# A change to a kernel

A Trainium2 kernel in Tile. Each change is traced through the code before it is run; then its result is given, and at the end why.

## The inputs

From the reference program:

~~~python
D_MODEL = 1024
BATCH = 1
SEQ = 256
DEPTH = 2
D_MIX = D_MODEL
GLA_HEADS = 4
GLA_DK = 64
GLA_DV = 128
GLA_QK = GLA_HEADS * GLA_DK
GLA_WIDTH = GLA_HEADS * GLA_DV
GLA_LOWRANK = 16
GLA_TAU = 16.0
GLA_CHUNK = 64
SSD_HEADS = 8
SSD_HEADDIM = 64
SSD_WIDTH = SSD_HEADS * SSD_HEADDIM
SSD_GROUPS = 2
SSD_STATE = 64
SSD_BC = SSD_GROUPS * SSD_STATE
SSD_CONV = 4
SSD_CONV_DIM = SSD_WIDTH + 2 * SSD_BC
SSD_CHUNK = 128
D_FF = 3584
N_EXPERTS = 8
TOP_K = 2
EPS = 1e-6
IN_SIZES = (GLA_QK, GLA_QK, GLA_WIDTH, GLA_WIDTH, GLA_LOWRANK,
            SSD_WIDTH, SSD_WIDTH, SSD_BC, SSD_BC, SSD_HEADS)
IN_SPLITS = [int(s) for s in np.cumsum(IN_SIZES)[:-1]]
D_IN_PROJ = int(sum(IN_SIZES))
kernel_name = "hybrid_gla_ssd_adaln_moe_trunk"
~~~

The reference program's inputs, by name, type and shape:

~~~text
x: float32 [1, 256, 1024]
c: float32 [1, 1024]
ada_w: float32 [2, 1024, 6144]
ada_b: float32 [2, 6144]
norm1_w: float32 [2, 1024]
w_in: float32 [2, 1024, 2840]
gla_a_w: float32 [2, 16, 256]
gla_a_b: float32 [2, 256]
gla_norm_w: float32 [2, 128]
conv_w: float32 [2, 4, 768]
conv_b: float32 [2, 768]
dt_bias: float32 [2, 8]
a_log: float32 [2, 8]
d_skip: float32 [2, 8]
ssd_norm_w: float32 [2, 512]
w_out: float32 [2, 1024, 1024]
norm2_w: float32 [2, 1024]
ffn_w_gate: float32 [1, 1024, 3584]
ffn_w_up: float32 [1, 1024, 3584]
ffn_w_down: float32 [1, 3584, 1024]
router_w: float32 [1, 1024, 8]
moe_w_gate: float32 [1, 8, 1024, 3584]
moe_w_up: float32 [1, 8, 1024, 3584]
moe_w_down: float32 [1, 8, 3584, 1024]
final_norm_w: float32 [1024]
~~~

## The kernel

This version passes the check below. Parts that the changes do not touch are left out, as marked.

~~~python
from collections import deque
from contextlib import ExitStack
import concourse.bass as bass
import concourse.tile as tile
from concourse import mybir
from concourse._compat import with_exitstack
F = mybir.dt.float32
R = mybir.dt.float32r
BF = mybir.dt.bfloat16
I32 = mybir.dt.int32
U32 = mybir.dt.uint32
AF = mybir.ActivationFunctionType
OP = mybir.AluOpType
AX = mybir.AxisListType
P = 128
# ... lines 16 to 18 left out
FF = 3584
FC = 512
NFC = FF // FC
NE = 8
# ... lines 23 to 29 left out
HALF = P // 2
# ... lines 31 to 43 left out
def trunk(ctx: ExitStack, tc: tile.TileContext, a: dict, out: bass.AP):
    nc = tc.nc
    pe, dve, act, pool, sp = nc.tensor, nc.vector, nc.scalar, nc.gpsimd, nc.sync
    const = ctx.enter_context(tc.tile_pool(name="const", bufs=1))
    wpool = ctx.enter_context(tc.tile_pool(name="wpool", bufs=NH))
    main = ctx.enter_context(tc.tile_pool(name="main", bufs=1))
# ... lines 50 to 52 left out
    def nm(s):
        uid[0] += 1
        return f"{s}_{uid[0]}"
    def ps_mm():
        return psum.tile([P, 512], F, name=nm("mm"), tag="mm", bufs=3)
    def ps_t():
        return psum.tile([P, 512], F, name=nm("pt"), tag="t", bufs=1)
# ... lines 60 to 71 left out
    debts, slots, inuse = deque(), deque(f"s{i}" for i in range(NH)), deque()
# ... lines 73 to 85 left out
        held = {taken[i] for i in raws}
# ... lines 87 to 97 left out
    def free_order(tags):
# ... lines 99 to 101 left out
        return sorted(tags, key=lambda g: last[g])
    def pump():
        n = len(raws)
        while n < len(extra) and state["dma"] < len(plan):
            i = state["dma"]
            kind, what, shape = plan[i]
            state["dma"] += 1
            if kind == "bar":
                continue
            if kind == "ada":
                l, j, k = what
                view = a["ada_w"][l, k * 256:(k + 1) * 256, j * D:(j + 1) * D].rearrange("(k p) n -> p k n", p=P)
            elif kind == "adah":
# ... lines 115 to 123 left out
            if i > 9 and late:
                late.popleft()()
# ... lines 126 to 131 left out
    def split_half(r, shape, i):
        n = shape[0] // 2
        src = r[:, i * n:(i + 1) * n]
# ... lines 135 to 143 left out
        act.activation(h, src, AF.Copy)
        dve.tensor_tensor(lo, src, h.bitcast(F), op=OP.subtract)
        return i * n, n, h, lo
    def split_whole(r, shape):
        n = shape[0] // 2
        (g0, h), (g1, lo) = slot(shape), slot(shape)
        act.activation(h, r, AF.Copy)
# ... lines 151 to 172 left out
    def fill(limit=99):
        while limit and (slots or state["spare"]) and state["next"] < len(plan):
            i = state["next"]
            kind, what, shape = plan[i]
            if kind == "bar":
# ... lines 178 to 181 left out
            if kind == "w":
# ... lines 183 to 201 left out
            elif kind == "ada" and state["debt"]:
                debts.append([what, i, 0])
                state["next"] += 1
                continue
            elif kind == "ada":
                ada_sum(*what, r)
            else:
                ada_half_sum(*what, r)
            state["next"] += 1
            used(i)
            pump()
    def lows(n=99):
        while put_off and n:
            n -= 1
            put_off.popleft()()
            put_off.popleft()()
    def pass_bar(limit=99):
        assert plan[state["next"]][0] == "bar"
        state["next"] += 1
        pump()
        fill(limit)
    def w_next():
        if state["lazy"] and not state["hold"]:
            fill()
        return ready.popleft()
    def w_done(more=True):
        slots.extend(inuse.popleft())
        if later:
            finalize()
        tick()
        if more and not state["lazy"] and not state["hold"]:
            fill()
    first = main.tile([P, 512], F, name="first", tag="rt", bufs=2)
    prow, brow, c_rows, jp = first[:102, 0:P], first[:96, P:256], first[:DK, 256:384], first[:, 384:512].bitcast(I32)
    sp.dma_start(c_rows, a["c"].rearrange("b (k p) -> (b k) p", p=P))
    x = main.tile([P, 2, D], F, name="x")
    pool.iota(jp, pattern=[[1, P]], base=0, channel_multiplier=-1)
    ident = const.tile([P, P], F, name="ident")
    dve.tensor_scalar(ident, jp, 0.0, None, op0=OP.is_equal)
    mhalf = const.tile([P, 8], F, name="mhalf")
    pool.memset(mhalf, -0.5)
    euler = const.tile([P, 2], F, name="euler")
    pool.memset(euler, 2.718281828459045)
    ones = const.tile([P, 1], F, name="ones")
    pool.memset(ones, 1.0)
    dtb = const.tile([P, 3, NL, 8], F, name="dtb")
    gaw = const.tile([P, NL, 256], F, name="gaw", tag="gaw")[:25]
    pool.memset(gaw, 0.0)
    rw = const.tile([P, DK, NE], F, name="rw")
    sw = const.tile([P, NL, DK, 24], F, name="sw", tag="sw")
    def load_x():
        for t in range(2):
            sp.dma_start(x[:, t, :], a["x"][0, t * P:(t + 1) * P, :])
    def small_loads():
        act.dma_start(brow, a["ada_b"].rearrange("l (s p) -> (l s) p", p=P))
        r0 = 0
        for name, n in (("norm1_w", 16), ("norm2_w", 16), ("gla_norm_w", 2), ("ssd_norm_w", 8), ("conv_b", 12)):
            act.dma_start(prow[r0:r0 + n, :], a[name].rearrange("l (k p) -> (l k) p", p=P))
            r0 += n
        act.dma_start(prow[r0:r0 + 48, :], a["conv_w"].rearrange("l w (k p) -> (l w k) p", p=P))
    small_loads()
    late = deque()
    def load_late(dst, src):
        late.append(lambda: sp.dma_start(dst, src))
    def load_sw(l):
        load_late(sw[:, l, :, 0:16], a["w_in"][l, :, 1536:1552].rearrange("(k p) n -> p k n", p=P))
        load_late(sw[:, l, :, 16:24], a["w_in"][l, :, 2832:2840].rearrange("(k p) n -> p k n", p=P))
    load_sw(0)
    for i, name in enumerate(("dt_bias", "a_log", "d_skip")):
        load_late(dtb[:, i], dram(a[name], 0, [[0, P], [8, NL], [1, 8]]))
    load_late(gaw[0:16], a["gla_a_w"].rearrange("l r d -> r l d"))
    load_late(gaw[24:25], a["gla_a_b"].rearrange("l (o d) -> o l d", o=1))
    load_sw(1)
    load_late(rw, a["router_w"][0].rearrange("(k p) e -> p k e", p=P))
    s_col = const.tile([P, DK], F, name="s_col")
    negA = const.tile([P, NL, 8], F, name="negA")
    pcol = const.tile([P, 102], F, name="pcol")
    bcol = const.tile([P, 2, 6, DK], F, name="bcol")
    mods = const.tile([P, NL, 6, DK], F, name="mods")
    msum = const.tile([P, NL, 6, DK], F, name="msum")
# ... lines 282 to 290 stand in the diff
    def pc(base, l, per, k):
        i = base + l * per + k
        return pcol[:, i:i + 1]
    def make_cols():
        p = ps_mm()
        pe.transpose(p[:, :102], prow, ident[:102, :102])
        pe.transpose(p[:, 128:224], brow, ident[:96, :96])
        act.activation(pcol, p[:, :102], AF.Copy)
        act.activation(bcol.rearrange("p l j k -> p (l j k)"), p[:, 128:224], AF.Copy)
    wide = {}
    accs = big("ada", [2, 2, 512])
    n_acc = [0]
    def ada_acc():
        n_acc[0] ^= 1
        return accs[:, n_acc[0]]
    def mult_add(acc, w, k):
        if k == 0:
            dve.tensor_scalar(acc, w, s_col[:, k:k + 1], None, op0=OP.mult)
        else:
            dve.scalar_tensor_tensor(acc, w, s_col[:, k:k + 1], acc, op0=OP.mult, op1=OP.add)
    def finalize():
        what = later.popleft()
        if what:
            ada_cols(*what)
            if what[2]:
                sums.popleft()
    def finalize_one():
        while later and not later[0]:
            later.popleft()
        if later:
            finalize()
    def ada_cols(l, j, hf):
        ks = slice(4 * hf, 4 * hf + 4)
        p = ps_t()
        for k in range(4):
            pe.transpose(p[:, k * P:(k + 1) * P], wide[l, j][:, hf, k * P:(k + 1) * P], ident)
        junk = main.tile([P, 512], F, name=nm("rt"), tag="rt", bufs=2)
        for k in range(4):
            act.activation(junk[:, k * P:(k + 1) * P], p[:, k * P:(k + 1) * P], AF.Copy,
                           accum_out=msum[:, l, j, 4 * hf + k:4 * hf + k + 1])
        dve.tensor_tensor(mods[:, l, j, ks], msum[:, l, j, ks], bcol[:, l, j, ks], op=OP.add)
    def ada_half_sum(l, j, hf, i, r):
        if (l, j) not in wide:
            wide[l, j] = ada_acc()
        for kk in range(4):
            mult_add(wide[l, j][:, hf], r[:, kk], 4 * i + kk)
    def ada_half_colsum(l, j, hf, p):
        for k in range(4):
            pe.matmul(p[:, k:k + 1], wide[l, j][:, hf, k * P:(k + 1) * P], ones, start=True, stop=True)
    def ada_half_cols(l, hf, p, mid=lambda: None):
        ks = slice(4 * hf, 4 * hf + 4)
        ada_half_colsum(l, 0, hf, p[:, 0:4])
        mid()
        dve.tensor_tensor(mods[:, l, 0:2, ks], p[:, 0:8].rearrange("p (j k) -> p j k", j=2), bcol[:, l, 0:2, ks],
                          op=OP.add)
    def ada_sum(l, j, i, r, kks=(0, 1)):
        if i == 0 and kks[0] == 0:
            ada_need(l, j - 2)
            wide[l, j] = ada_acc()
        acc = wide[l, j].rearrange("p h n -> p (h n)")
        for kk in kks:
            mult_add(acc, r[:, kk], 2 * i + kk)
        if i == 3 and kks[-1] == 1:
            sums.append(6 * l + j)
            later.extend([None] * 4 + [(l, j, 0), (l, j, 1)])
    def ada_need(l, j):
        while debts and 6 * debts[0][0][0] + debts[0][0][1] <= 6 * l + j:
            pay(1)
        while sums and sums[0] <= 6 * l + j:
            finalize()
    def mm3(ps, xh, xl, wh, wl, start, stop):
        pe.matmul(ps, xh, wh, start=start, stop=False)
        pe.matmul(ps, xl, wh, start=False, stop=False)
        pe.matmul(ps, xh, wl, start=False, stop=stop)
    def new_row():
        return main.tile([P, D], F, name=nm("row"), tag="row", bufs=1)
    def row_half(row, col, hf, p):
        for k in range(4):
            kk = hf * 4 + k
            pe.matmul(p[:, k * P:(k + 1) * P], col[:, kk:kk + 1].to_broadcast([P, P]), ident, start=True, stop=True)
        act.activation(row[:, hf * 512:(hf + 1) * 512], p, AF.Copy)
    def row_bcast(col):
        row = new_row()
        for hf in range(2):
            row_half(row, col, hf, ps_mm())
# ... lines 376 to 401 left out
    def scaled(eng, tmp, src, scale, shift):
        for k in range(len(scale)):
            if eng is act and shift is None:
                act.activation(tmp[:, k], src[:, k], AF.Copy, scale=scale[k])
            elif eng is act:
                act.activation(tmp[:, k], src[:, k], AF.Identity, scale=scale[k], bias=shift[k])
            elif shift is None:
                dve.tensor_scalar(tmp[:, k], src[:, k], scale[k], None, op0=OP.mult)
            else:
                dve.tensor_scalar(tmp[:, k], src[:, k], scale[k], shift[k], op0=OP.mult, op1=OP.add)
    def split_tmp(src, scale):
        return main.tile([P, len(scale), src.shape[-1]], F, name=nm("sct"), tag="rt", bufs=2)
    def split_cols(dst_h, dst_l, src, scale, shift=None, eng=dve):
        tmp = split_tmp(src, scale)
        scaled(act, tmp, src, scale, shift)
        (dve.tensor_copy if eng is dve else lambda o, i: act.activation(o, i, AF.Copy))(dst_h, tmp)
        dve.tensor_tensor(dst_l, tmp, dst_h.bitcast(F), op=OP.subtract)
    def split_pair(a0, a1, mid=None):
# ... lines 420 to 424 left out
        for i in range(2):
            act.activation((a0, a1)[i][0], tmps[i], AF.Copy)
# ... lines 427 to 430 left out
        h = main.tile([P, DK, 256], R, name=nm("hTh"), tag="hTh")
# ... lines 432 to 439 left out
    def transpose4(src, hf, p):
        for k in range(4):
            kk = 4 * hf + k
            pe.transpose(p[:, k * P:(k + 1) * P], src[:, kk * P:(kk + 1) * P], ident)
# ... lines 444 to 454 left out
    def down_part(ys, t, xT, part, first, last, hfs=(0, 1)):
        k, wh, wl = part
        for hf in hfs:
            hs = slice(hf * 512, (hf + 1) * 512)
            mm3(ys[t][hf], xT[0][:, k, halves_of(t)], xT[1][:, k, halves_of(t)], wh[:, 0, hs], wl[:, 0, hs],
# ... lines 460 to 467 left out
    def handoff(ys, row, xT, k0s, norm, t0_work):
# ... lines 469 to 475 left out
        for hf in range(2):
            for i, part in enumerate(parts):
                down_part(ys, 0, xT, part, False, i == 3, (hf,))
            finalize_one()
            residual(ys[0], row, 0, hf)
# ... lines 481 to 483 left out
        for i, part in enumerate(parts):
            down_part(ys, 1, xT, part, False, i == 3, (0,))
# ... lines 486 to 491 left out
        residual(ys[1], row, 1, 0)
        for i, part in enumerate(parts):
            down_part(ys, 1, xT, part, False, i == 3, (1,))
# ... lines 495 to 498 left out
            if i == 1:
                pv = [norm_T(0, 0, dg0, ps_t()), norm_T(0, 1, dg0, ps_mm())]
        hT = new_hT()
        norm_split(pv, hT, 0, ams, sh)
        residual(ys[1], row, 1, 1)
# ... lines 504 to 514 left out
    am = const.tile([P, DK], F, name="am")
    rwa = const.tile([P, DK, NE], F, name="rwa")
    cst = const.tile([P, NE], F, name="cst")
    def router_consts():
        dve.scalar_tensor_tensor(am, mods[:, 1, 4], 1.0, pcol[:, 24:32], op0=OP.add, op1=OP.mult)
        dve.tensor_tensor(rwa, rw, am[:, :, None].to_broadcast([P, DK, NE]), op=OP.mult)
        p = ps_t()
# ... lines 522 to 526 left out
    def tok_part(ps, hT, t, part, base=0):
        k0, n, wh, wl = part
        for k in range(n):
            kk = base + k0 + k
            mm3(ps, hT[0][:, kk, halves_of(t)], hT[1][:, kk, halves_of(t)], wh[:, k], wl[:, k], kk == 0, kk == 7)
    def quarters(pss):
        return [p[:, h * 256:(h + 1) * 256] for p in pss for h in range(2)]
    def col_part(pss, hT, part, base=0, shared=False):
        k0, n, wh, wl = part
        for ct, ps in enumerate(pss):
            cs = slice(ct * P, (ct + 1) * P)
            for k in range(n):
                kk = base + k0 + k
                mm3(ps, wh[:, k, cs], wl[:, k, cs], hT[0][:, kk], hT[1][:, kk],
                    kk == 0 and not (shared and ct % 2), kk == 7 and not (shared and ct % 2 == 0))
    def first_t0(pss, held):
        def go(hT, mid):
            pss.extend([ps_mm(), ps_mm()])
# ... lines 545 to 561 left out
    def zeroed(mp):
# ... lines 563 to 569 left out
        pool.tensor_copy(alrT[0:1, 0:1], btri[0:1, 0:1])
# ... lines 571 to 577 left out
    def mixer(l, mp, zs, hT, pz, held):
        swh = mp.tile([P, DK, 24], R, name=nm("swh"), tag="swh")
        swl = mp.tile([P, DK, 24], R, name=nm("swl"), tag="swl")
        def small_split():
            act.activation(swh, sw[:, l], AF.Copy)
# ... lines 583 to 598 left out
        def x_done():
            for j in range(2):
                act.activation(xin[:, 2 * j:2 * j + 2, 3:259], px[j].rearrange("p (c t) -> p c t", c=2), AF.Copy)
        px, pq = None, []
        if l == 0:
# ... lines 604 to 611 left out
            def norm_half(i, pv):
                am = norm_cols(0, 0, 1, i)
                args = []
                for j in range(2):
                    k0 = 4 * i + 2 * j
                    args.append((hT[0][:, k0:k0 + 2], hT[1][:, k0:k0 + 2], pv[j],
# ... lines 618 to 621 left out
                split_pair(*args)
# ... lines 623 to 631 left out
            pc_ = ps_t()
# ... lines 633 to 635 left out
            pz.extend([ps_mm(), ps_mm()])
# ... lines 637 to 643 left out
            pc_ = ps_t()
            ada_half_colsum(0, 1, 1, pc_[:, 4:8])
            shared_part(pq, 0)
            pv = [norm_x(1, 0, ps_mm())]
            ada_half_cols(0, 1, pc_)
            pv.append(norm_x(1, 1, ps_t()))
# ... lines 650 to 658 left out
        psw = ps_t()
# ... lines 660 to 662 left out
        for t in range(2):
            act.activation(sz[:, t], pz[t], AF.Silu)
# ... lines 665 to 667 left out
        def delta():
            p = ps_t()
# ... lines 670 to 688 left out
        act.activation(xin[:, 4:6, 3:259], pbc.rearrange("p (c t) -> p c t", c=2), AF.Copy)
# ... lines 690 to 698 left out
        act.activation(xc[:, 0:4], xc[:, 0:4], AF.Silu)
        act.activation(xc[:, 4:6], xc[:, 4:6], AF.Silu)
# ... lines 701 to 703 left out
        pl = ps_t()
# ... lines 705 to 719 left out
        for j in range(2):
            act.activation(qkT[:, 2 * j:2 * j + 2].rearrange("p c t -> p (c t)"), pq[j], AF.Copy)
# ... lines 722 to 725 left out
        def x_tok(t, p):
            for ct in range(4):
                pe.transpose(p[:, ct * P:(ct + 1) * P], xc[:, ct, halves_of(t)], ident)
            act.activation(xtok[:, t], p, AF.Copy)
# ... lines 730 to 732 left out
        def v_part(ps, base):
            part = w_next()
            for t in range(2):
                tok_part(ps[t], hT, t, part, base)
            w_done()
        ees = []
        def decay(t, pcb):
            pcb = [q.rearrange("p (h i) -> p h i", h=4) for q in pcb]
            for h in range(8):
                pe.matmul(pcb[h // 4][:, h % 4], dta[:, t, h:h + 1].to_broadcast([P, P]), tri, start=True, stop=True)
            if t == 0:
                both = big("q4", [2, 8, P])
                ees.extend((both[:, 0], both[:, 1]))
# ... lines 746 to 754 left out
        def masked(t):
            gm = mp.tile([P, 2, P], F, name=nm("gm"), tag="gm", bufs=1)
            dve.tensor_tensor(gm, pGv[:, t], tri[:, None, :].to_broadcast([P, 2, P]), op=OP.mult)
# ... lines 758 to 761 left out
        pv = [ps_mm(), ps_mm()]
# ... lines 763 to 769 left out
        pb = ps_mm()
        pbv = pb.rearrange("p (d t) -> p d t", d=2)
        for dt_ in range(2):
            for t in range(2):
                pe.matmul(pbv[:, dt_, halves_of(t)], la[:, t, halves_of(dt_)], btri, start=True, stop=True)
        pcum = ps_t()
        pe.matmul(pcum[:, :16], tri, dta.rearrange("p t h -> p (t h)"), start=True, stop=True)
        x_tok(1, xp[1])
        blast = mp.tile([P, 2, 4], F, name=nm("bl"), tag="bl")
        act.activation(blast, pbv[:, :, 63::64], AF.Copy)
        cum = mp.tile([P, 2, 8], F, name=nm("cum"), tag="cum")
        act.activation(cum, pcum[:, :16].rearrange("p (t h) -> p t h", t=2), AF.Copy)
# ... lines 782 to 817 left out
        pG = ps_mm()
# ... lines 819 to 824 left out
        for t in range(2):
            act.activation(v[:, t], pv[t], AF.Copy)
        point(l, 4)
        pg = [ps_mm(), ps_mm()]
        mg = big("xm", [2, D])
        def contrib(c, p):
# ... lines 831 to 833 left out
            for dt_ in range(2):
                for b in range(2):
                    ps_ = slice(b * 64, (b + 1) * 64)
                    src = p[ps_, dt_ * 256 + b * P:dt_ * 256 + (b + 1) * P]
                    dst = s_pad[c][ps_, 2 * dt_ + b, :]
                    if c == 0:
                        dve.tensor_copy(dst, src)
                    else:
                        dve.scalar_tensor_tensor(dst, s_pad[c - 1][ps_, 2 * dt_ + b, :],
                                                 eb[ps_, dt_, c * 64 + 63:c * 64 + 64], src,
# ... lines 844 to 881 left out
        p = ps_t()
# ... lines 883 to 886 left out
        for c in range(3):
            o = (c % 2) * 64
            act.activation(ktt[o:o + 64, c, :], p[o:o + 64, (c // 2) * 256:(c // 2 + 1) * 256], AF.Copy)
# ... lines 890 to 892 left out
        p = ps_t()
# ... lines 894 to 903 left out
        pst = ps_t()
        pe.matmul(pst, btok, xdl, start=True, stop=True)
        for g in range(2):
            ps_ = slice(g * 64, (g + 1) * 64)
            act.activation(s_ssd[ps_, g * 256:(g + 1) * 256], pst[ps_, g * 256:(g + 1) * 256], AF.Copy)
# ... lines 909 to 916 left out
        pyi = ps_mm()
# ... lines 918 to 930 left out
        for t in range(2):
            act.activation(sg[:, t], pg[t], AF.Silu)
        point(l, 5)
        mT = new_hT()
        def merged_T(t, k0):
            ts_ = halves_of(t)
            cols = [pc(34, l, 4, k) if k0 else pc(32, l, 1, 0) for k in range(4)]
            split_cols(mT[0][:, k0:k0 + 4, ts_], mT[1][:, k0:k0 + 4, ts_], transpose4(mg[:, t], k0 // 4, ps_mm()),
# ... lines 939 to 946 left out
        py = [ps_pair(), ps_pair()]
# ... lines 948 to 958 left out
    def down(ys, c, ths, mid=None):
        for i in range(4):
            k, n, wh, wl = w_next()
            for t in range(len(ys)):
                down_part(ys, t, ths, (2 * (i // 2) + k, wh, wl), c == 0 and i == 0, False)
# ... lines 964 to 968 left out
    def new_th(fp, width, bufs=1):
        th = fp.tile([P, 4, width], R, name=nm("fth"), tag="fth", bufs=bufs)
        tl = fp.tile([P, 4, width], R, name=nm("ftl"), tag="ftl", bufs=bufs)
        return th, tl
    def halves_tiles():
        return (main.tile([P, 512], R, name=nm("yh"), tag="rt", bufs=2),
                main.tile([P, 640], R, name=nm("yl"), tag="xn", bufs=2)[:, :512])
    def transp(h, ths, t, ps=ps_t):
        pv = transpose4(h, 0, ps())
        act.activation(ths[0][:, :, halves_of(t)], pv, AF.Copy)
        dve.tensor_tensor(ths[1][:, :, halves_of(t)], pv, ths[0][:, :, halves_of(t)].bitcast(F), op=OP.subtract)
    def tok_product(hT, nt):
        pss = [ps_mm() for _ in range(nt)]
        for i in range(4):
            part = w_next()
            for t in range(nt):
                tok_part(pss[t], hT, t, part, 4 * (i // 2))
            w_done(i < 3)
        return pss
    def silu(fp, pss):
        s = fp.tile([P, len(pss), FC], F, name=nm("fsg"), tag="fsg", bufs=2)
        for i, p in enumerate(pss):
            act.activation(s[:, i], p, AF.Silu)
        fill()
        return s
    def gated(s, pss):
        for i, p in enumerate(pss):
            dve.tensor_tensor(s[:, i], p, s[:, i], op=OP.mult)
        fill()
    def dense(fp, hT, ys, first, at):
        def col_product():
            pss = [ps_mm(), ps_mm()]
            for i in range(4):
                col_part(quarters(pss), hT, w_next(), 4 * (i // 2), shared=True)
                w_done(i < 3)
            return pss
        pg, held = first
        first_rest(pg, held, hT)
        s0 = silu(fp, pg)
        gated(s0, tok_product(hT, 2))
        ths = None
        for c in range(1, NFC):
            s = silu(fp, col_product())
            at(c)
            if c == 1:
                ths = new_th(fp, 256, 2)
                for t in range(2):
                    transp(s0[:, t], ths, t, (ps_t, ps_mm)[t])
            gated(s, col_product())
            nxt = new_th(fp, 256, 2)
            sv = s.rearrange("p i (k t) -> p (i k) t", k=2)
            act.activation(nxt[0], sv, AF.Copy)
            dve.tensor_tensor(nxt[1], sv, nxt[0].bitcast(F), op=OP.subtract)
            down(ys, c - 1, ths)
            ths = nxt
        return ths
    def modal(narrow, body):
        if narrow is None:
            body(False)
        else:
            with tc.If(narrow == 1) as cmp:
                body(True)
            with cmp.Else():
                body(False)
    def mm_slots(dsts, nar):
        for ps, xs, wh, _, start, _ in dsts:
            if nar:
                pe.matmul(ps, xs[:, 0:HALF].rearrange("p s two -> p (s two)"), wh, start=start, stop=False)
            else:
                pe.matmul(ps, xs[:, :, 0], wh, start=start, stop=False)
                pe.matmul(ps, xs[:, :, 1], wh, start=False, stop=False)
        for ps, xs, _, wl, _, stop in dsts:
            both = xs[:, 0:HALF].rearrange("p s two -> p (s two)")
            pe.matmul(ps, both if nar else xs[:, :, 0], wl, start=False, stop=stop)
    def whole(more=True):
        parts = [w_next(), w_next()]
        def done():
            w_done(False)
            w_done(more)
        return parts, done
    def moe_order(experts):
        prev = None
        for e in experts:
            for c in range(NFC):
                for kind in "GU":
                    for i in range(2):
                        yield kind, e, c, i
                if prev:
                    for i in range(2):
                        yield ("D",) + prev + (i,)
                prev = (e, c)
# ... lines 1060 to 1073 stand in the diff
                if nar:
                    pe.matmul(p[:, ks], src[:, ks], fold, start=True, stop=True)
                else:
                    pe.transpose(p[:, ks], src[:, ks], ident)
            return p
        def blocks(t, nar):
# ... lines 1080 to 1109 stand in the diff
                ops[e] = operand(e)
            X, narrow, _ = ops[e]
            if kind in "GU" and not i:
                ps[(kind,) + key] = ps_mm()
            if (kind, c, i) == ("D", 0, 0):
                ys[e] = ps_pair()
            parts, done = whole()
            dsts = []
            for k0, m, wh, wl in parts:
                for k in range(m):
                    if kind in "GU":
                        kk = 4 * i + k0 + k
                        dsts.append((ps[(kind,) + key], X[:, kk], wh[:, k], wl[:, k], kk == 0, kk == 7))
                    elif kind == "L":
                        dsts.append((ys[e][i], th[key][:, k0 + k], wh[:, k], wl[:, k], False, k0 + k == 3))
                    else:
                        kk = 2 * i + k0 + k
                        for hf in range(2):
# ... lines 1128 to 1146 stand in the diff
                at(e, c, "GU".index(kind) * 2 + i, ys)
            elif kind == "D":
                e1, c1 = (e, c + 1) if c + 1 < NFC else (experts[experts.index(e) + 1], 0)
                at(e1, c1, 4 + i, ys)
            else:
                at(e, NFC, i, ys)
        assert not due
        return ys[experts[-1]]
    def glu_items(wg, wu, wd, each=None):
        def down(c):
            for i in range(2):
                f0 = c * FC + i * 256
                w_item(wd[f0:f0 + 256, :].rearrange("(k p) n -> p k n", p=P), [2, D])
                if each:
                    each()
        for c in range(NFC):
            for w in (wg, wu):
                for i in range(2):
                    w_item(w[i * 512:(i + 1) * 512, c * FC:(c + 1) * FC].rearrange("(k p) n -> p k n", p=P), [4, FC])
                    if each:
                        each()
            if c:
                down(c - 1)
        down(NFC - 1)
    def moe_items(experts, index=lambda e: e):
        wg, wu, wd = a["moe_w_gate"][0], a["moe_w_up"][0], a["moe_w_down"][0]
        def item(kind, e, c, i):
            f0 = c * FC
            if kind in "GU":
                w, r, n = wg if kind == "G" else wu, slice(i * 512, (i + 1) * 512), slice(f0, f0 + FC)
            elif kind == "D":
                w, r, n = wd, slice(f0 + i * 256, f0 + (i + 1) * 256), slice(0, D)
            else:
                w, r, n = wd, slice(f0, f0 + FC), slice(i * 512, (i + 1) * 512)
            def view():
                return w[bass.ds(index(e), 1), r, n].rearrange("o (k p) n -> p (o k) n", p=P)
            w_item(view, [2, D] if kind == "D" else [4, FC])
        for t in moe_order(experts):
            item(*t)
    def moe(mo, ys, row, mT):
        l = 1
        for tag in MOE_TAGS + MOE_SLOTS:
            pools[tag] = mo
        lg = mo.tile([P, 2, 8], F, name="lg")
        mx = mo.tile([P, 2, 8], F, name="mx")
        ix = mo.tile([P, 2, 8], U32, name="ix")
        ixf = mo.tile([P, 2, 8], F, name="ixf")
        oh = mo.tile([P, 2, 2, 8], F, name="oh")
        pr = mo.tile([P, 2, 2], F, name="pr")
# ... lines 1196 to 1203 stand in the diff
        strib = mo.tile([P, P], BF, name="strib")
        pool.tensor_tensor(strib, tri, ident, op=OP.subtract)
        onesb = mo.tile([P, P], BF, name="onesb")
# ... lines 1207 to 1215 stand in the diff
        dve.scalar_tensor_tensor(fold, fold, 1.0, pm2[:, 0], op0=OP.is_le, op1=OP.mult)
        few = mo.tile([P, NE], I32, name="few")
        turns = mo.tile([P, 4, 2], F, name="turns")
        pool.iota(turns[:, :, 0], pattern=[[1, 4]], base=0, channel_multiplier=0, allow_small_or_imprecise_dtypes=True)
        pool.iota(turns[:, :, 1], pattern=[[-1, 4]], base=7, channel_multiplier=0, allow_small_or_imprecise_dtypes=True)
        key = mo.tile([P, NE], F, name="key")
        pick = mo.tile([P, NE, NE], F, name="pick")
        info = mo.tile([P, 8, NE], F, name="info")
        order = mo.tile([P, 8, NE], F, name="order")
        ids = mo.tile([P, 2, NE], I32, name="ids")
        lend(*MOE_TAGS)
        xT = big("xm", [DK, 256])
        def stat_T(t, hf, p):
            pv = transpose4(x[:, t], hf, p)
            ks = slice(4 * hf, 4 * hf + 4)
            act.activation(xT[:, ks, halves_of(t)], pv, AF.Copy)
        def logits(t, p, hf):
            for kk in range(4 * hf, 4 * hf + 4):
                pe.matmul(p[:, 0:8], xT[:, kk, halves_of(t)], rwa[:, kk], start=kk == 0, stop=kk == 7)
        def choose(t, p, r):
            dve.scalar_tensor_tensor(lg[:, t], p[:, 0:8], r, cst, op0=OP.mult, op1=OP.add)
            dve.max(mx[:, t], lg[:, t])
            dve.max_index(ix[:, t], mx[:, t], lg[:, t])
            dve.tensor_copy(ixf[:, t], ix[:, t])
            dve.tensor_tensor(oh[:, t], iota_s[:, None, :8].to_broadcast([P, 2, 8]),
                              ixf[:, t, 0:2, None].to_broadcast([P, 2, 8]), op=OP.is_equal)
            dve.tensor_tensor(mb[:, t], oh[:, t, 0], oh[:, t, 1], op=OP.add)
        parts = last_parts((0, 2))
        state["hold"] = True
        sq0, fin0, _ = row_stats(0)
        sq1, fin1, _ = row_stats(1)
        for hf in range(2):
            for i, part in enumerate(parts):
                down_part(ys, 0, mT, part, False, i == 3, (hf,))
            residual(ys[0], row, 0, hf)
            sq0(hf)
        r0 = fin0()
        for i, part in enumerate(parts):
            down_part(ys, 1, mT, part, False, i == 3, (0,))
        residual(ys[1], row, 1, 0)
        sq1(0)
        pl = [ps_mm(), ps_mm()]
        for i, part in enumerate(parts):
            down_part(ys, 1, mT, part, False, i == 3, (1,))
            w_done()
            if i == 1:
                stat_T(0, 0, ps_t())
                stat_T(0, 1, ps_mm())
        lend("hTl")
        tp = ps_pair()
        stat_T(1, 0, tp[0])
        for hf in range(2):
            logits(0, pl[0], hf)
        logits(1, pl[1], 0)
        residual(ys[1], row, 1, 1)
        slots.extend(MOE_SLOTS)
        turn_over(*[taken[i] for i in sorted(raws)[:MOE_TURNED]])
        assert state["part"] is None
        state["wide"] = state["apart"] = True
        fill(1)
        stat_T(1, 1, tp[1])
        sq1(1)
        g2 = new_row()
        row_half(g2, mods[:, l, 5], 0, ps_mm())
        choose(0, pl[0], r0)
        logits(1, pl[1], 1)
        row_half(g2, mods[:, l, 5], 1, ps_y(turn[0]))
        r1 = fin1()
        choose(1, pl[1], r1)
        lend("xm")
        pp = ps_mm()
        pe.matmul(pp[:, 0:8], strib, mb[:, 0], start=True, stop=True)
        pe.matmul(pp[:, 8:16], strib, mb[:, 1], start=True, stop=False)
        pe.matmul(pp[:, 8:16], onesb, mb[:, 0], start=False, stop=True)
        pe.matmul(pp[:, 16:24], onesb, mb[:, 0], start=True, stop=False)
# ... lines 1291 to 1303 stand in the diff
            dve.reciprocal(pr[:, :, 0:1], pr[:, :, 0:1])
            dve.tensor_tensor(pr[:, :, 1:2], pr[:, :, 1:2], pr[:, :, 0:1], op=OP.mult)
            for t in range(2):
                dve.tensor_scalar(gates[:, t], oh[:, t, 0], pr[:, t, 0:1], None, op0=OP.mult)
                dve.scalar_tensor_tensor(gates[:, t], oh[:, t, 1], pr[:, t, 1:2], gates[:, t], op0=OP.mult, op1=OP.add)
        xg = []
        pTs = const.tile([P, 2, 2, P], R, name="pTs", tag="gaw")
        pm_ = const.tile([P, NL * DK * 24], F, name="pm", tag="sw")[:, :2 * P].rearrange("p (t s) -> p t s", t=2)
        def load_fnw():
            w = big("hTh", [2, D])[:, 0]
            pool.dma_start(w, dram(a["final_norm_w"], 0, [[0, P], [1, D]]))
            return w
        arranged = [False]
        def columns(i):
            if arranged[0] and i:
                return [order[:, q:q + 2, i] for q in (0, 2, 4)]
            return [c[:, :, i] for c in (pos, mr, gates)]
        def arrange():
            iota_e = iota_s[:, :NE]
            for t in range(2):
                dve.tensor_copy(info[:, t], pos[:, t])
                dve.tensor_copy(info[:, 2 + t], mr[:, t])
                dve.tensor_copy(info[:, 4 + t], gates[:, t])
            dve.tensor_copy(info[:, 6], cnt)
            dve.tensor_copy(info[:, 7], iota_e)
            dve.scalar_tensor_tensor(key, cnt, float(NE), iota_e, op0=OP.mult, op1=OP.add)
            dve.memset(key[:, 0:1], -1.0)
            dve.tensor_tensor(pick, key[:, None, :].to_broadcast([P, NE, NE]),
                              key[:, :, None].to_broadcast([P, NE, NE]), op=OP.is_lt)
            dve.tensor_reduce(key, pick, axis=AX.X, op=OP.add)
            dve.tensor_tensor(pick, key[:, None, :].to_broadcast([P, NE, NE]),
                              turns.rearrange("p a b -> p (a b)")[:, :, None].to_broadcast([P, NE, NE]), op=OP.is_equal)
            picked = main.tile([P, 512], F, name=nm("rt"), tag="rt", bufs=2).rearrange("p (q i e) -> p q i e", q=8, i=NE)
            dve.tensor_tensor(picked, pick[:, None].to_broadcast([P, 8, NE, NE]),
                              info[:, :, None, :].to_broadcast([P, 8, NE, NE]), op=OP.mult)
            dve.tensor_reduce(order, picked, axis=AX.X, op=OP.add)
            dve.tensor_scalar(ids[:, 0], order[:, 6], float(HALF), None, op0=OP.is_le)
            dve.tensor_copy(ids[:, 1], order[:, 7])
        def slot_map(e, base):
            pm = pm_
            pos, mr = columns(e)[:2]
            if base:
                sl = mo.tile([P, 2], F, name=nm("sl"), tag="sl", bufs=2)
                dve.tensor_scalar(sl, pos, float(-base), None, op0=OP.add)
            for t in range(2):
                dve.tensor_scalar(pm[:, t], iota_s, (sl if base else pos)[:, t:t + 1], mr[:, t:t + 1],
                                  op0=OP.is_equal, op1=OP.mult)
            return pm
        def pairs(e):
            pos, mr = columns(e)[:2]
            for t in range(2):
                dve.tensor_scalar(pm2[:, t], iota_h, pos[:, t:t + 1], mr[:, t:t + 1], op0=OP.is_equal, op1=OP.mult)
        def gather(pm, hf, ps):
            p = ps()
            for k in range(4):
                kk = hf * 4 + k
                for t in range(2):
                    pe.matmul(p[:, k * P:(k + 1) * P], x[:, t, kk * P:(kk + 1) * P], pm[:, t], start=t == 0, stop=t == 1)
            return (p.rearrange("p (k s) -> p k s", k=4), [am[:, 4 * hf + k:4 * hf + k + 1] for k in range(4)],
                    [shc[:, 4 * hf + k:4 * hf + k + 1] for k in range(4)])
        def gathered(e, hf):
            ks = slice(4 * hf, 4 * hf + 4)
            if len(xg) < 2 and e % 2 == len(xg):
                xg.append(big(("hTh", "hTl")[e % 2], [DK, P, 2], R))
            return xg[e % 2][:, ks, :, 0], xg[e % 2][:, ks, :, 1]
        def slots_T(e, pm, ps=ps_t, narrow=None):
            pT = pTs[:, e % 2]
            p = ps()
            def body(nar):
                for t in range(2):
                    pe.transpose(p[:, t * P:(t + 1) * P], (pm2 if nar else pm)[:, t], ident)
            modal(narrow, body)
            act.activation(pT, p[:, :256].rearrange("p (t s) -> p t s", t=2), AF.Sign)
            return pT
        def y_split(y, hf, row=None):
            src = y[hf]
            if row is not None:
                src = mo.tile([P, 512], F, name=nm("ys"), tag="gs")
                dve.tensor_tensor(src, y[hf], row[:, hf * 512:(hf + 1) * 512], op=OP.mult)
            yh, yl = halves_tiles()
            act.activation(yh, src, AF.Copy)
            dve.tensor_tensor(yl, src, yh.bitcast(F), op=OP.subtract)
            return yh, yl
        def combine(e, pT, yhl, hf, first, dst, ps=ps_mm):
            hs = slice(hf * 512, (hf + 1) * 512)
            for t in range(2):
                p = ps()
# ... lines 1391 to 1400 left out
        def finisher(fnw):
# ... lines 1402 to 1409 left out
            def write():
# ... lines 1411 to 1418 left out
                for t in range(2):
                    if t:
                        act.activation(xf[:, t], xf[:, t], AF.Copy, scale=rs[t])
# ... lines 1422 to 1428 left out
        split_pair(*[gathered(0, hf) + gather(pm, hf, ps) for hf, ps in enumerate((ps_t, ps_mm))])
# ... lines 1430 to 1436 left out
        narrow = {0: is_narrow(0)}
# ... lines 1438 to 1441 left out
        def split_slots(e, hf):
            dst, (src, scale, shift) = gathered(e, hf), gather(m["pm"], hf, free)
            def body(nar):
                w = HALF if nar else P
                split_cols(*[d[:, :, :w] for d in dst], src[:, :, :w], scale, shift, act)
            modal(narrow[e][1], body)
        def at(e, c, t, ys):
            nonlocal acc, fnw
            where = (c, t)
            if e == 0:
# ... lines 1452 to 1457 left out
                if where == (2, 3):
                    pT[0] = slots_T(0, pm, free, narrow[0][0])
# ... lines 1460 to 1468 left out
            else:
                if where == (0, 5):
                    m["y"][0] = y_split(ys[e - 1], 0)
                if where == (1, 0):
                    m["y"][1] = y_split(ys[e - 1], 1)
# ... lines 1474 to 1479 left out
            if e < NE - 1:
                if where == (3, 1):
                    narrow[e + 1] = is_narrow(e + 1)
# ... lines 1483 to 1486 left out
                if where == (4, 3):
                    pT[e + 1] = slots_T(e + 1, m["pm"], free, narrow[e + 1][0])
# ... lines 1489 to 1498 left out
            elif where == (NFC, 0):
                m["y"][0] = y_split(ys[e], 0, g2)
        acc = fnw = None
        y = run_experts(mo, list(range(NE)), lambda e: (xg[e % 2],) + narrow[e], fold, at)
        extra.remove("xm")
        sq, write = finisher(fnw)
        y1 = mo.tile([P, 512], F, name=nm("ys"), tag="us")
# ... lines 1506 to 1512 left out
        with tc.If(over > 0):
            xg.clear()
            arranged[0] = False
            for e in range(NE):
                pm = slot_map(e, P)
                for hf in range(2):
                    split_cols(*gathered(e, hf), *gather(pm, hf, ps_mm))
# ... lines 1520 to 1525 left out
                y = run_experts(mo, [e], lambda e: (xg[e % 2], None, None), fold, lambda *_: None)
# ... lines 1527 to 1587 left out
    with tc.tile_pool(name="mix0", bufs=1) as mp:
# ... lines 1589 to 1600 left out
        py, g1, mT = mixer(0, mp, zs, None, [], [])
    with tc.tile_pool(name="ffn", bufs=1) as fp:
        pools["spare"] = fp
        pss, held = [], []
        hT = handoff(py, g1, mT, (0, 2), (0, 16, 4, 3), first_t0(pss, held))
        ys = [ps_pair(), ps_pair()]
        g2 = [None]
        def at(c):
            if c == NFC - 1:
                g2[0] = row_bcast(mods[:, 0, 5])
        ths = dense(fp, hT, ys, (pss, held), at)
# ... lines 1612 to 1614 left out
        pz, held = [], []
        hT = handoff(ys, g2[0], ths, (0, 2), (1, 0, 1, 0), first_t0(pz, held))
    with tc.tile_pool(name="mix1", bufs=1) as mp:
        py, g1, mT = mixer(1, mp, zeroed(mp)[1](), hT, pz, held)
    with tc.tile_pool(name="moe", bufs=1) as mo:
# ... lines 1620 to 1623 left out
def kernel(**inputs):
# ... lines 1625 to 1629 left out
    for name in _INS:
        v = np.ascontiguousarray(inputs[name])
        arrays["in_" + name] = v
        aps[name] = nc.dram_tensor("in_" + name, v.shape, mybir.dt.from_np(v.dtype), kind="ExternalInput").ap()
    o = nc.dram_tensor("out_0", (1, 256, D), F, kind="ExternalOutput").ap()
# ... lines 1635 to 1638 left out
~~~

## The check

Each version is built for the chip and then run in the instruction-level simulator with its race detector on. The run must end, and the outputs must be finite and agree with the reference within bounds. A version can fail by a data race, a semaphore race, a deadlock, NaN or inf, wrong values, a read of memory that it has not written, or a refusal by the build. The simulator fills memory that was never written with NaN and refuses most reads of bytes that still belong to an earlier tile. Tile gives a tile its slot at its first write; tiles of one tag take their slots in the order in which the code first writes them, while other ready work may be reordered; a deadlock over slots is found when the kernel is built.

## Change 1, to the kernel above

~~~diff
--- before.py
+++ after.py
@@ -282,9 +282,9 @@
     pt = ps_t()
     pe.transpose(pt[:, :DK], c_rows, ident[:DK, :DK])
     act.activation(s_col, pt[:, :DK], AF.Silu)
-    tri = const.tile([P, P], F, name="tri")
+    tri = const.tile([P, P], F, name="tri", tag="tri")
     dve.tensor_scalar(tri, jp, 0.0, None, op0=OP.is_ge)
-    btri = const.tile([P, P], F, name="btri")
+    btri = const.tile([P, P], F, name="btri", tag="btri")
     dve.tensor_scalar(btri, jp, 0.0, 1.0 / 16.0, op0=OP.is_ge, op1=OP.mult)
     dve.memset(btri[0:64, 64:128], 0.0)
     bmask = btri.bitcast(I32)
@@ -1060,14 +1060,12 @@
         for i in range(2):
             yield ("L",) + prev + (i,)
     def run_experts(mo, experts, operand, fold, at):
-        gs, us, sil, th, ys, ops = {}, {}, {}, {}, {}, {}
+        gs, gw, us, sil, hid, th, ys, ops = {}, {}, {}, {}, {}, {}, {}, {}
         due, ps = {}, {}
         order = list(moe_order(experts))
         where = {t: n for n, t in enumerate(order)}
-        def copied(tag, p):
-            out = mo.tile([P, FC], F, name=nm(tag), tag=tag)
-            act.activation(out, p, AF.Copy)
-            return out
+        def rows(tag):
+            return mo.tile([P, FC], F, name=nm(tag), tag=tag)
         def folded(src, nar, p):
             for k in range(4):
                 ks = slice(k * P, (k + 1) * P)
@@ -1080,30 +1078,41 @@
             return t.rearrange("p (k t) -> p k t", k=4)[:, :, :HALF if nar else P]
         def put(n, f, *args):
             due.setdefault(n, []).append((f, args))
-        def copy(kind, key):
-            (gs if kind == "G" else us)[key] = copied("gs" if kind == "G" else "us", ps.pop((kind,) + key))
-        def gate(key):
-            src, p = gs.pop(key), ps_t()
-            s = sil[key] = mo.tile([P, FC], F, name=nm("fsg"), tag="fsg")
+        def gate_rows(key):
+            p = ps.pop(("G",) + key)
+            g, w = gs[key], gw[key] = rows("gs"), rows("gw")
+            return lambda nar: act.activation(g if nar else w, p, AF.Copy if nar else AF.Silu)
+        def up_rows(key):
+            p, t = ps.pop(("U",) + key), rows("us")
+            us[key] = t
+            src, q = gs.pop(key), ps_t()
+            s = sil[key] = mo.tile([P, 4, HALF], F, name=nm("fsg"), tag="fsg")
             def body(nar):
-                folded(src, nar, p)
-                act.activation(blocks(s, nar), blocks(p, nar), AF.Silu)
-            modal(ops[key[0]][2], body)
+                act.activation(t, p, AF.Copy)
+                if nar:
+                    folded(src, nar, q)
+                    act.activation(s, blocks(q, nar), AF.Silu)
+            return body
         def hidden(key):
-            src, p, s = us.pop(key), ps_mm(), sil[key]
+            src, s, w = us.pop(key), sil[key], gw[key]
+            p = hid[key] = ps_mm()
             def body(nar):
-                folded(src, nar, p)
-                sv = blocks(s, nar)
-                dve.tensor_tensor(sv, blocks(p, nar), sv, op=OP.mult)
-            modal(ops[key[0]][2], body)
+                if nar:
+                    folded(src, nar, p)
+                    dve.tensor_tensor(s, blocks(p, nar), s, op=OP.mult)
+                else:
+                    dve.tensor_tensor(w, w, src, op=OP.mult)
+            return body
         def parted(key):
             t = th[key] = mo.tile([P, 4, P, 2], R, name=nm("fth"), tag="fth", bufs=2)
-            s = sil.pop(key)
+            s, p, w = sil.pop(key), hid.pop(key), gw.pop(key)
             def body(nar):
-                sv, tv = blocks(s, nar), t[:, :, :HALF if nar else P]
+                if not nar:
+                    folded(w, nar, p)
+                sv, tv = s if nar else blocks(p, nar), t[:, :, :HALF if nar else P]
                 act.activation(tv[:, :, :, 0], sv, AF.Copy)
                 dve.tensor_tensor(tv[:, :, :, 1], sv, tv[:, :, :, 0].bitcast(F), op=OP.subtract)
-            modal(ops[key[0]][2], body)
+            return body
         for n, (kind, e, c, i) in enumerate(order):
             key = (e, c)
             if (kind, c, i) == ("G", 0, 0):
@@ -1128,19 +1137,27 @@
                             hs = slice(hf * 512, (hf + 1) * 512)
                             dsts.append((ys[e][hf], th[key][:, kk], wh[:, k, hs], wl[:, k, hs], c == 0 and kk == 0,
                                          c == NFC - 1 and kk == 3))
-            modal(narrow, lambda nar: mm_slots(dsts, nar))
             late = key >= LATE_SPLITS
-            if not late:
-                done()
             if kind in "GU" and i:
-                put(n, copy, kind, key)
+                put(n, gate_rows if kind == "G" else up_rows, key)
             if (kind, i) == ("U", 1):
                 lag = 1 if key == (experts[-1], NFC - 1) else 2
-                put(n, gate, key)
                 put(n + lag, hidden, key)
                 put(n + lag + 1, parted, key)
-            for f, args in due.pop(n, ()):
-                f(*args)
+            steps = due.pop(n, ())
+            here = [f(*args) for f, args in steps if late and args[0][0] == e]
+            if here:
+                def both(nar):
+                    mm_slots(dsts, nar)
+                    for f in here:
+                        f(nar)
+                modal(ops[e][2], both)
+            else:
+                modal(narrow, lambda nar: mm_slots(dsts, nar))
+                if not late:
+                    done()
+                for f, args in steps:
+                    modal(ops[args[0][0]][2], f(*args))
             if late:
                 done()
             if kind in "GU":
@@ -1196,8 +1213,8 @@
         mr = mo.tile([P, 2, 8], F, name="mr")
         mb = mo.tile([P, 2, 8], BF, name="mb")
         gates = mo.tile([P, 2, 8], F, name="gates")
-        pos = mo.tile([P, 2, 8], F, name="pos")
-        cnt = mo.tile([P, 8], F, name="cnt")
+        poscnt = mo.tile([P, 24], F, name="poscnt")
+        pos, cnt = poscnt[:, 0:16].rearrange("p (t e) -> p t e", t=2), poscnt[:, 16:24]
         cmx = mo.tile([P, 1], F, name="cmx")
         cmi = mo.tile([P, 1], I32, name="cmi")
         shc = mods[:, l, 3]
@@ -1207,9 +1224,9 @@
         pool.memset(onesb, 1.0)
         iota_s = mo.tile([P, P], F, name="iota_s")
         pool.iota(iota_s, pattern=[[1, P]], base=0, channel_multiplier=0, allow_small_or_imprecise_dtypes=True)
-        iota_h = mo.tile([P, P], F, name="iota_h")
+        iota_h = const.tile([P, P], F, name="iota_h", tag="btri")
         pool.iota(iota_h, pattern=[[1, HALF], [0, 2]], base=0, channel_multiplier=0, allow_small_or_imprecise_dtypes=True)
-        fold = mo.tile([P, P], F, name="fold")
+        fold = const.tile([P, P], F, name="fold", tag="tri")
         pool.iota(fold, pattern=[[-2, P]], base=0, channel_multiplier=1, allow_small_or_imprecise_dtypes=True)
         pm2 = mo.tile([P, 2, P], F, name="pm2")
         dve.tensor_scalar(pm2[:, 0], fold, 0.0, None, op0=OP.is_ge)
@@ -1291,13 +1308,12 @@
         pe.matmul(pp[:, 16:24], onesb, mb[:, 1], start=False, stop=True)
         for t, r in enumerate((r0, r1)):
             dve.tensor_scalar(mr[:, t], mb[:, t], r, None, op0=OP.mult)
-        dve.tensor_copy(pos, pp[:, 0:16].rearrange("p (t e) -> p t e", t=2))
+        dve.tensor_copy(poscnt, pp[:, 0:24])
         dve.tensor_scalar(few, pp[:, 16:24], float(HALF), None, op0=OP.is_le)
         def second_weights():
             dve.tensor_tensor(pr[:, :, 0], mx[:, :, 1], mx[:, :, 0], op=OP.subtract)
             pool.tensor_tensor(pr[:, :, 1], euler, pr[:, :, 0], op=OP.pow)
         def make_gates():
-            dve.tensor_copy(cnt, pp[:, 16:24])
             dve.tensor_reduce(cmx, cnt, axis=AX.X, op=OP.max)
             dve.tensor_scalar(cmi, cmx, float(-P), 0.0, op0=OP.add, op1=OP.max)
             dve.tensor_scalar(pr[:, :, 0:1], pr[:, :, 1:2], 1.0, None, op0=OP.add)
~~~

### Trace

1. The diff in order.
   - `tri` and `btri` get explicit tags in `const`.
   - `copied`, `copy` and `gate` become `gate_rows` and `up_rows`. There is a new tag "gw", and `fsg` shrinks to [P,4,HALF].
   - `hidden` keeps its `ps_mm` tile in `hid`, and `parted` now folds the wide case.
   - The loop collects `steps`, and late ones of the same expert go into the matmuls' If (`both`).
   - `pos` and `cnt` become views of `poscnt`, with one copy of 24 columns.
   - `iota_h` and `fold` move to `const` under tags "btri" and "tri".

2. Can `fold` and `iota_h` overwrite masks still in use? Printed readers of `tri` are `decay`, `masked`, the `pcum` matmul and `pool.tensor_tensor(strib, tri, ident, op=OP.subtract)`. All stand in the code before `pool.iota(fold, ...)`. `btri` is read in the mixers and in `zeroed`, before `moe`. Each new tile is first written after those readers, and its slot waits for their release. Both old tiles are [P,P] F, so size agrees. No later reader is printed; lines 1391 to 1428 are left out.

3. Is `poscnt` written in full before use? `dve.tensor_copy(poscnt, pp[:, 0:24])` covers columns 0:16 (`pos`) and 16:24 (`cnt`). The matmuls write `pp` 0:8, 8:16 and 16:24 before it. `make_gates` then reads `cnt` for `cmx`. VectorE reading PSUM and writing SBUF fp32 is legal. Closed.

4. Wide arithmetic. `p` holds rows of slots with the products of both halves summed, since `mm_slots` accumulates `xs[:, :, 0]` and `xs[:, :, 1]` when not narrow. Silu on it is therefore complete: `w = silu(G)`, then `w*us`, then the transpose in `parted`. In the narrow branch, G is copied, folded to `q`, Silu goes to `s` [P,4,64], `us` is folded into `p`, and the product goes to `s`. Shapes are [P,4,64] on both sides. `sv` in PSUM with `tv[...,0]` in SBUF gives one PSUM input, which the Trainium skill's PSUM page allows. Values hold.

5. Does a path read an unwritten tile? `g`, `s` and the narrow use of `p` are written and read only under `nar`; `w` only under not `nar`. All bodies use `ops[key[0]][2]` (through `ops[e][2]` in `both`, where `args[0][0] == e`), so one key takes one branch throughout. Closed.

6. Does `both` drop steps? When `here` is non-empty, steps of another expert are ignored. At G0 of a new expert the only step is `parted` of the former one, so `here` is empty and the else branch runs it. At D1 of a former expert, `hidden` of the new one is run by the else branch too. Otherwise all steps of an n share the expert. None is lost.

7. PSUM "mm", 3 buffers. `hid` lives from `hidden` to `parted`. At the trip where `parted` runs, the next product has one tile and `hid` another; the third remains for `ps_mm`. In the first trips: G(0,1), hid(0,0), U(0,1) make exactly three. This fits if the order of release is kept.

8. SBUF sizes: "gw" adds 2048 bytes, `fsg` loses 1024, `iota_h` and `fold` lose 512 each from `mo` into reused slots. The net is 0, and `poscnt` is 96 bytes against 64 plus 32. No growth.

9. Lifetime of each one-buffer tag over the order. `mo` has `bufs=1` and `rows` passes no `bufs`, so "gw" has one slot. For the first expert, `prev` is None in chunk 0, so no D items follow it: n=0 G0, 1 G1, 2 U0, 3 U1 (chunk 0); 4 G0, 5 G1, 6 U0, 7 U1 (chunk 1); 8, 9 D of chunk 0; 10, 11 G of chunk 2.
   - Chunk 0: `gate_rows` at 1, `up_rows` at 3, `hidden` at 3+2=5, `parted` at 6.
   - Chunk 1: `gate_rows` at 5, `up_rows` at 7, `hidden` at 9, `parted` at 10.
   - Chunk 2: `gate_rows` at 11.

10. "gs": chunk 0 is last read at 3 and chunk 1 is written at 5. "us": last read at 5, next write at 7. "fsg": last read at 6, next write at 7. These close without any reordering.

11. "gw": chunk 0 is written at 1, rewritten by `dve.tensor_tensor(w, w, src, op=OP.mult)` at 5, and read by `folded(w, nar, p)` at 6. Chunk 1's write `act.activation(g if nar else w, ...)` stands at 5, before that read. At 5 the list is [`hidden`(0,0), `gate_rows`(0,1)]. So the second "gw" tile asks for the only slot while the first still has a reader in a later step. A middle trip has no such overlap: chunk 1 is read at 10 and chunk 2 is written at 11.

12. Can reordering undo it? In the overflow loop `narrow` is None, so the bodies are plain instructions; the PE transposes of `parted` may run first. In the main call each step sits in its own `tc.If`, given that `narrow[0]` from `is_narrow(0)` holds conditions (its lines are left out). An If is scheduled as one discrete unit. The ACT write in the If at 5 would wait for PE transposes in the If at 6, and both blocks stand on the engines in program order unless whole Ifs are exchanged. If they keep their order, the slot is never released: a cycle over "gw" found at build. Whether Tile may move one whole If past two others is not shown.

13. Forecast. The remaining changes close in the printed lines, including the reuse of the `tri` and `btri` slots. The one fault is the single "gw" slot, asked for at n=5 while its old tile is read at n=6, across separate If blocks. It depends only on the order of items, not on data. A slot deadlock at build is the likelier end; a pass remains possible if whole Ifs can be reordered.

Verdict before the run: it deadlocks (chance of passing: 36 in 100).

### Result

The version deadlocked.

~~~text
DeadlockException: Deadlock detected!
Tile hTh_2234_16349 (needed by I-16350, InstDMACopy from kernel.py::1330) is waiting for a slot of tag 'hTh' of pool 'main' (bufs=1); all of that tag's slots are held by hTh_666_5118.
Tile gw_704_5375 (needed by I-5376, BassTileConditionalBlock from kernel.py::1029) is waiting for a slot of tag 'gw' of pool 'moe' (bufs=1); all of that tag's slots are held by gw_685_5241.
Tile xm_712_5451 (needed by I-5452, InstDMACopy from kernel.py::126) is waiting for a slot of tag 'xm' of pool 'main' (bufs=1); all of that tag's slots are held by xm_673_5156.
If the tiles on a line above must be live at the same time, raise bufs= for their tag or give some of them another tag.
  line 1651, in kernel: with tile.TileContext(nc) as tc:
~~~

## Trying a fix

Step 11 found it: `gw_685` is chunk 0's tile, still owed to `parted` at n=6, and `gw_704` is chunk 1's, wanted by the conditional block at n=5. The `hTh` and `xm` lines likely follow from that stall. `parted` must precede `gate_rows` there.

~~~diff
--- before.py
+++ after.py
@@ -1144,5 +1144,5 @@
                 lag = 1 if key == (experts[-1], NFC - 1) else 2
                 put(n + lag, hidden, key)
-                put(n + lag + 1, parted, key)
+                put(n + lag + (key != (experts[0], 0)), parted, key)
             steps = due.pop(n, ())
             here = [f(*args) for f, args in steps if late and args[0][0] == e]
~~~

At n=5 the list becomes `hidden`, `parted`, `gate_rows`, because the first two are queued at n=3. The old "gw" tile is then finished before the new one is written, also in the overflow call. No SBUF is added, and `hid` gives back its PSUM buffer one item earlier. Chunk 0's `th` is first read at n=8. The remaining risk is a second slot fault hidden behind this one. Chance of passing: 73 in 100.

The patched version passed the check.

The run confirms that with `hidden`, `parted`, `gate_rows` in that order at n=5 the build ends and the check passes, with the `hTh` and `xm` waits gone as well; the patched version was not run on a chip. That `parted` must come first holds for one slot: the message also offers a larger `bufs=`, which was not tried. The patch cures the fault and keeps the whole change. It gives up one item of distance: in the first chunk no item's matmuls stand between `hidden` and `parted`. Whether the overflow branch was taken is not shown. No other place needs the same mend in the printed lines.

## Why change 1 failed

The rule behind the message: with `bufs=1` a tag's next tile waits until the last use of the tile that holds the slot is done, and here that use stood in a later If. Before the change no tile that `copy` wrote at a G item lived until `parted`. "gs" ended in `gate` at n=3, and "fsg" was first written there and its next tile only at 7, after `parted` at 6.

On a chip. The build stops while the instructions are being ordered, so no program exists and nothing reaches a chip.

The trace in hindsight. The forecast was right, and step 11 decided it: its list at n=5 and its read at 6 hold. Step 12 is too wide where it says that each step sits in its own `tc.If`: for late keys the steps of the same expert share one If with the matmuls in `both`, as step 6 has it. `LATE_SPLITS` is not printed, but either way items 5 and 6 are separate If blocks, so the forecast does not change. Step 12 left open whether whole Ifs could be exchanged. The result settles it for the failing place: the waiting instruction is a conditional block, and no exchange rescued it. The patched version exchanges the two steps in the code's own order and passes.

To carry over. When a software-pipelined loop gives a value a longer life in a one-slot tag, list the steps of the trips that differ from the middle ones, such as the first, where interleaved items are missing, and check that the last use of the old tile is placed before the next first write. Among plain instructions the scheduler may still run the older use first; an If block is scheduled as one unit, so where whole Ifs keep their order, the order in the code matters most.
